# A change to a kernel

A Trainium2 kernel in raw Bass. Each change is traced through the code before it is run; then its result is given, and at the end why.

## The inputs

From the reference program:

~~~python
D_MODEL = 1024
BATCH = 1
SEQ = 256
DEPTH = 2
N_MIXERS = 2
N_A_LAYERS = (DEPTH + N_MIXERS - 1) // N_MIXERS
N_B_LAYERS = DEPTH // N_MIXERS
ATTN_HEAD_DIM = 128
ATTN_HEADS = D_MODEL // ATTN_HEAD_DIM
MOBA_BLOCK = 256
MOBA_TOPK = 3
Q_CHUNK = 128
ROPE_THETA = 10000.0
SSM_EXPAND = 2
SSM_D_INNER = SSM_EXPAND * D_MODEL
SSM_HEAD_DIM = 64
SSM_HEADS = SSM_D_INNER // SSM_HEAD_DIM
SSM_GROUPS = 8
SSM_HEADS_PER_GROUP = SSM_HEADS // SSM_GROUPS
SSM_STATE = 128
SSM_CONV = 4
SSM_CHUNK = 128
SSM_CONV_DIM = SSM_D_INNER + 2 * SSM_GROUPS * SSM_STATE
SSM_IN_DIM = SSM_D_INNER + SSM_CONV_DIM + SSM_HEADS
D_FF = 2816
EPS = 1e-6
DEPTH_2 = 1
HG_HEADS = 8
HG_DK = 128
HG_DV = D_MODEL // HG_HEADS
HG_CHUNK = 64
RET_HEADS = 8
RET_DV = D_MODEL // RET_HEADS
RET_DK = RET_DV // 2
RET_CHUNK = 128
ROPE_BASE = 10000.0
HG_Q = HG_HEADS * HG_DK
HG_V = HG_HEADS * HG_DV
RET_Q = RET_HEADS * RET_DK
RET_V = RET_HEADS * RET_DV
D_IN = sum(SPLITS)
_drawn_inputs = setup_inputs
def setup_inputs(seed=0):
    out = dict(first_inputs(seed))
    for name, value in second_inputs(seed + 1).items():
        if name != "x":
            out[name + "_2"] = value
    return out
def setup_inputs(seed=0):
    import zlib
    import numpy as np
    out = dict(_drawn_inputs(seed))
    spreads = {}
    factors = {'attn_q_norm': 4.641,
     'attn_k_norm': 5.414,
     'ssm_conv_b': 3.041,
     'norm_g_2': 6.492,
     'b_ada_2': 6.115,
     'hg_lb_logits_2': 8.0,
     'hg_norm_g_2': 8.0,
     'ret_norm_g_2': 8.0}
    for name, (base, spread) in spreads.items():
        noise = np.random.default_rng([zlib.crc32(name.encode()), seed]).standard_normal(out[name].shape)
        drawn = base * np.exp(spread * noise) if base else spread * noise
        out[name] = __import__('jax').numpy.asarray(drawn.astype(out[name].dtype))
    for name, factor in factors.items():
        out[name] = (out[name] * factor).astype(out[name].dtype)
    return out
~~~

## The kernel

This version passes the check below. Parts that the changes do not touch are left out, as marked.

~~~python
from contextlib import ExitStack
import numpy as np
import concourse.bass as bass
from concourse import mybir
F32 = mybir.dt.float32
R32 = mybir.dt.float32r
I32 = mybir.dt.int32
U32 = mybir.dt.uint32
ALU = mybir.AluOpType
ACT = mybir.ActivationFunctionType
X_AXIS = mybir.AxisListType.X
P = 128
SEQ = 256
TT = SEQ // P
D = 1024
KD = D // P
# ... lines 17 to 19 left out
EPS = 1e-6
HEADS = 8
HD = 128
SCALE = HD ** -0.5
# ... lines 24 to 27 left out
SH = 32
# ... lines 29 to 35 left out
HG_C = 64
# ... lines 37 to 98 left out
FFNS = ("ffn1_0", "ffn2_0", "ffn1_1", "ffn2_1")
FIRST_UNIT, UNITS = {}, 0
for _name, _n in STAGES:
    FIRST_UNIT[_name] = UNITS
    UNITS += _n
def place(unit, step=0, per=0):
    return unit + per * step, unit % SLOTS, unit // SLOTS + per // SLOTS * step
def build(nc, w, out):
    with ExitStack() as ctx:
        sems = {}
        def sem(name):
            if name not in sems:
                sems[name] = ctx.enter_context(nc.semaphore(name))
            return sems[name]
        counts = {}
        def in_order(engine, name):
            def order(*instructions):
                for i in instructions:
                    i.then_inc(sem(name), 1)
                counts[name] = counts.get(name, 0) + len(instructions)
                engine.wait_ge(sem(name), counts[name])
            return order
# ... lines 121 to 149 left out
        sumsq = keep("sumsq", [P, 2, TT])
        meansq = keep("meansq", [P, TT])
        rstd = keep("rstd", [P, TT])
        half_rstd_and_use = keep("half_rstd_and_use", [P, TT + 1])
        half_rstd, table_use = half_rstd_and_use[:, 0:TT], half_rstd_and_use[:, TT:TT + 1]
        neg_half = keep("neg_half", [P, 2 * SH])
        gate2 = keep("gate2", [P, D])
# ... lines 157 to 160 left out
        psum = ctx.enter_context(nc.psum_tensor("psum", [P, 8, 512], F32))
# ... lines 162 to 177 left out
        xn = norm("xn", [P, TT, D])
# ... lines 179 to 245 left out
        ada_in = zoned("pair", "ada_in", [P, 2, 3 * D])
        ada = zoned("sum", "ada", [P, 3 * D], offset=12 * D)
# ... lines 248 to 253 left out
        hg_v = zoned("value", "hg_v", [P, TT, D])
# ... lines 255 to 258 left out
        out_a = zoned("key", "out_a", [P, TT, D])
        square_a = zoned("exp", "square_a", [P, TT, D])
        ret_qk = zoned("ret_qk", "ret_qk", [P, TT, 2, D // 2])
        ret_v = zoned("ret_v", "ret_v", [P, TT, D])
# ... lines 263 to 267 left out
        out_b = zoned("exp", "out_b", [P, TT, D])
        square_b = zoned("sum", "square_b", [P, TT, D])
        gate_a = zoned("out_gate", "gate_a", [P, TT, D])
        gate_b = zoned("query", "gate_b", [P, TT, D])
        mT_hi = zoned("pair", "mT_hi", [P, KD, SEQ], R32)
        mT_lo = zoned("value", "mT_lo", [P, KD, SEQ], R32)
        scaled = zoned("key", "scaled", [P, TT, D])
        const2 = r("const2", [P, SECOND_W])
        rot = r("rot", [P, 3, RH, RHALF])
        gain_row = r("gain_row", [P, D])
        sig = r("sig", [P, TT, 512])
        lb = r("lb", [P, HEADS])
        lb_rest = r("lb_rest", [P, HEADS])
        lb_top = r("lb_top", [P, HEADS])
        lb_e = r("lb_e", [P, 2, HEADS])
        hg_last = r("hg_last", [P, HEADS, SEQ // HG_C])
# ... lines 284 to 289 stand in the diff
        def halves_of(name, k0, n0, width=512):
            src = w[name][0].rearrange("(k p) n -> p k n", p=P)
            return [(k, src[:, k0 + k:k0 + k + 2, n0:n0 + width]) for k in (0, 2)]
        def load_unit(sp, unit, halves, step=0, per=0):
            n, slot, turn = place(unit, step, per)
            if unit >= SLOTS:
                sp.wait_ge(sem("lo_ready"), n - (SLOTS - 1))
            for dst, src in halves:
                sp.dma_start(dst, src).then_inc(sem(f"landed_{slot}"), 16)
        def step_weights(part, slot):
            return part[:, slot, 0:2 * SH * KD].rearrange("p (k n) -> p k n", k=KD)
        def split_hi(act, unit, step=0, per=0):
            if unit >= UNITS:
                return
            n, slot, turn = place(unit, step, per)
            act.wait_ge(sem(f"landed_{slot}"), 16 * PARTS * (turn + 1))
            if unit >= SLOTS:
                act.wait_ge(sem("unit_used"), n - (SLOTS - 1))
            to, src = w_hi[:, slot, :], raw[:, slot, :]
            if unit == FIRST_UNIT["ssm_dt"]:
                to, src = (step_weights(part, slot)[:, :, 0:SH] for part in (w_hi, raw))
            act.activation(to, src, ACT.Copy).then_inc(sem("hi_ready"), 1)
        def split_lo(dve, unit, step=0, per=0):
            if unit >= UNITS:
                return
            n, slot, _ = place(unit, step, per)
            dve.wait_ge(sem("hi_ready"), n + 1)
            to, src, hi = w_lo[:, slot, :], raw[:, slot, :], w_hi[:, slot, :]
            if unit == FIRST_UNIT["ssm_dt"]:
                to = step_weights(w_hi, slot)[:, :, SH:2 * SH]
                src, hi = (step_weights(part, slot)[:, :, 0:SH] for part in (raw, w_hi))
            dve.tensor_tensor(to, src, hi.bitcast(F32), ALU.subtract).then_inc(sem("lo_ready"), 1)
        def raw_unit(slot):
            return raw[:, slot, :].rearrange("p (k n) -> p k n", k=4)
        def load_linear(sp, stage, name, n0, k0s, chunks):
            u = FIRST_UNIT[stage]
            for c in range(chunks):
                for k0 in k0s:
                    slot = u % SLOTS
                    load_unit(sp, u, [(raw_unit(slot)[:, k:k + 2, :], src)
                                      for k, src in halves_of(name, k0, n0 + 512 * c)])
                    u += 1
        def use_unit(pe, unit, step=0, per=0):
            n, slot, _ = place(unit, step, per)
            pe.wait_ge(sem("lo_ready"), n + 1)
            return (w_hi[:, slot, :].rearrange("p (k n) -> p k n", k=4),
                    w_lo[:, slot, :].rearrange("p (k n) -> p k n", k=4))
# ... lines 337 to 343 stand in the diff
                if ready:
# ... lines 345 to 371 stand in the diff
                tiles = [(c, psum[:, banks[c // 2], (c % 2) * SEQ:(c % 2 + 1) * SEQ], slice(c * P, (c + 1) * P))
                         for c in range(4)]
                for kk in range(4):
                    k = 4 * j + kk
                    if ready:
                        pe.wait_ge(sem(ready[0] + "_hi"), ready[1] + k + 1)
                    for c, to, cs in tiles:
                        pe.matmul(to, hi[:, kk, cs], hT_hi[:, k, :], start=k == 0 and c % 2 == 0, stop=False,
                                  skip_group_check=True)
                        pe.matmul(to, lo[:, kk, cs], hT_hi[:, k, :], start=False, stop=False, skip_group_check=True)
                for kk in range(4):
                    k = 4 * j + kk
                    if ready:
                        pe.wait_ge(sem(ready[0]), ready[1] + k + 1)
                    for c, to, cs in tiles:
                        m = pe.matmul(to, hi[:, kk, cs], hT_lo[:, k, :], start=False, stop=k == KD - 1,
                                      skip_group_check=True)
                m.then_inc(sem("unit_used"), 1)
                if j == 0 and between:
                    between()
        def turned_x_bank(n, k):
            banks = {0: (2, 3, 4, 6, 7), 2: (4, 5, 6, 7, 2), 4: (2, 7, 4, 6, 5), 5: (2, 3, 4, 5, 6), 6: (2, 5, 4, 6, 7)}.get(n, (2, 3, 4, 6, 5))
            return banks[k if k < 2 else k // 2 + 1]
        def turned_x(n, k):
            at_ = (k % 2) * SEQ if k >= 2 else 0
# ... lines 397 to 412 stand in the diff
                squares(act, n)
                act.wait_ge(sem("rstd"), rstd_count(n, 0))
                for cs in HALVES:
                    act.activation(xn[:, 0, cs], x[:, 0, cs], ACT.Copy, scale=rstd[:, 0:1]).then_inc(sem("xn_0"), 1)
            if gain:
                hT_hi_tiles(act, n, gain, range(KD))
            if deferred:
                squares(act, n)
            split_hi(act, late_unit)
        def hT_hi_tiles(act, n, gain, ks):
            for k in ks:
                act.wait_ge(sem("xT"), KD * n + last_of_bank(k) + 1)
                act.activation(hT_hi[:, k, :], turned_x(n, k), ACT.Copy, scale=col(gain[0], gain[1] + k))\
# ... lines 426 to 434 left out
        def tokenwise_norm_pool(pool, n):
            order = in_order(pool, "gpsimd_order")
            pool.wait_ge(sem("sumsq"), 4 * n + 2)
            order(pool.tensor_scalar(meansq[:, :], sumsq[:, 0, :], 1.0, EPS, ALU.mult, ALU.add))
            for t in range(TT):
                ts = slice(t, t + 1)
                pool.wait_ge(sem("sumsq"), 4 * n + 2 + t + 1)
                order(pool.tensor_tensor(meansq[:, ts], meansq[:, ts], sumsq[:, 1, ts], ALU.add))
                pool.tensor_tensor(rstd[:, ts], meansq[:, ts], neg_half[:, ts], ALU.pow).then_inc(sem("rstd"), 1)
        def norm_pool(pool, n):
            order = in_order(pool, "gpsimd_order")
            pool.wait_ge(sem("sumsq"), 4 * n + 2)
            order(pool.tensor_scalar(meansq[:, :], sumsq[:, 0, :], 1.0, EPS, ALU.mult, ALU.add))
            pool.wait_ge(sem("sumsq"), 4 * (n + 1))
            order(pool.tensor_tensor(meansq[:, :], meansq[:, :], sumsq[:, 1, :], ALU.add))
            pool.tensor_tensor(rstd[:, :], meansq[:, :], neg_half[:, 0:TT], ALU.pow).then_inc(sem("rstd"), 1)
        def ffn_norm_pool(pool, n):
            norm_pool(pool, n)
            pool.wait_ge(sem("rstd"), rstd_count(n))
            pool.tensor_scalar(half_rstd[:, :], rstd[:, :], 0.5, 0.0, ALU.mult, ALU.add).then_inc(sem("half_rstd"), 1)
        def norm_dve(dve, n, gain, deferred, units=()):
            early, late = units[:-1], units[-1:]
            if not deferred:
                dve.wait_ge(sem("rstd"), rstd_count(n, 1))
                for cs in HALVES:
                    dve.tensor_scalar(xn[:, 1, cs], x[:, 1, cs], rstd[:, 1:2], None, ALU.mult).then_inc(sem("xn_1"), 1)
            if gain:
                all_first = n in (2, 3, 5)
                hT_lo_tiles(dve, n, gain, range(KD if all_first else 4))
                for unit in early:
                    split_lo(dve, unit)
                if not all_first:
                    hT_lo_tiles(dve, n, gain, range(4, KD))
            for unit in late:
                split_lo(dve, unit)
        def second_and_third(stage):
            return FIRST_UNIT[stage] + 1, FIRST_UNIT[stage] + 2
        def norm_pe(pe, n, deferred, xn_before=0):
            if not deferred:
                pe.wait_ge(sem("x_added"), 4 * n)
# ... lines 475 to 482 left out
            for k in range(KD):
                for t in range(TT):
                    if k % 4 == 0:
                        if n:
                            pe.wait_ge(sem("x_added"), 4 * (n - 1) + 2 * (k // 4) + t + 1)
                        else:
                            pe.wait_ge(sem("x_in"), 16 * TT)
# ... lines 490 to 533 left out
        def ffn_pe(pe, f, n, before_last=None):
            done = NFC * FFNS.index(f)
            first, second_, loop, last = ffn_units(f)
            def gate_and_up(u, c, parity, step=0, per=0, ready=False):
                banks = pair_banks(parity)
                for j in range(2):
                    n_, slot, _ = place(u + j, step, per)
                    hi, lo = (part[:, slot, :].rearrange("p (k n) -> p k n", k=4) for part in (w_hi, w_lo))
# ... lines 542 to 565 left out
                    m.then_inc(sem("unit_used"), 1)
            def banks_free(c):
                pe.wait_ge(sem("ffn_hid"), done + c - 1)
            def down(u, c, parity, step=0, per=0, start=False):
# ... lines 570 to 572 left out
                hi, lo = (part[:, slot, :].rearrange("p (k n) -> p k n", k=2) for part in (w_hi, w_lo))
# ... lines 574 to 581 left out
                m.then_inc(sem("unit_used"), 1)
            def last_down(u, c):
                hi, lo = (part[:, u % SLOTS, :].rearrange("p (k n) -> p k n", k=2) for part in (w_hi, w_lo))
                pe.wait_ge(sem("lo_ready"), u + 1)
                pe.wait_ge(sem("ffn_hidT"), done + c + 1)
                for h in range(2):
                    cs = slice(512 * h, 512 * h + 512)
                    for t in range(TT):
# ... lines 590 to 595 left out
                        m.then_inc(sem("unit_used" if h and t else "down_part"), 1)
# ... lines 597 to 618 left out
        def ffn_act(act, f, n):
            done = NFC * FFNS.index(f)
            first, second_, loop, last = ffn_units(f)
            def silu(u, c, parity, step=0, per=0):
                act.wait_ge(sem("unit_used"), place(u + 1, step, per)[0] + 1)
                act.wait_ge(sem("ffn_hid"), done + c)
                for t in range(TT):
                    act.activation(silu_g[:, t, :], psum[:, pair_banks(parity)[t], 0:FC], ACT.Silu,
                                   scale=rstd[:, t:t + 1]).then_inc(sem("ffn_silu"), 1)
# ... lines 628 to 631 left out
            act.wait_ge(sem("rstd"), rstd_count(n))
# ... lines 633 to 651 left out
            act.wait_ge(sem("unit_used"), last + 3)
# ... lines 653 to 655 left out
        def ffn_dve(dve, f, before_last=None, ada=None):
# ... lines 657 to 672 left out
            def hidden_lo(c, parity):
                dve.wait_ge(sem("ffn_hidT_hi"), done + c + 1)
                hi, lo = hidT_parts[parity]
# ... lines 676 to 712 left out
            dve.wait_ge(sem("half_rstd"), FFNS.index(f) + 1)
            for h in range(2):
                cs = slice(512 * h, 512 * h + 512)
                for t in range(TT):
                    if h and t:
                        dve.wait_ge(sem("unit_used"), last + 5)
                    else:
                        dve.wait_ge(sem("down_part"), 3 * FFNS.index(f) + 2 * h + t + 1)
                    dve.scalar_tensor_tensor(x[:, t, cs], psum[:, 4 + 2 * t + h, :], half_rstd[:, t:t + 1], x[:, t, cs],
                                             ALU.mult, ALU.add).then_inc(sem("x_added"), 1)
        def start_sp(sp):
            for t in range(TT):
                sp.dma_start(x[:, t, :], w["x"][0, t * P:(t + 1) * P, :]).then_inc(sem("x_in"), 16)
# ... lines 726 to 733 left out
        def start_pool(pool):
            pool.memset(neg_half[:, :], -0.5).then_inc(sem("neg_half"), 1)
            pool.wait_ge(sem("neg_half"), 1)
# ... lines 737 to 776 left out
        def ada_dve(dve, k, piece):
# ... lines 778 to 780 left out
            else:
                dve.wait_ge(sem("ada"), ADA_PIECES * (k - 1) + piece + 1)
# ... lines 783 to 913 left out
        def attn_pe(pe):
# ... lines 915 to 925 left out
            def wo_tile(j, k, ts=range(TT)):
                n = BY_ROWS[j][1]
                hi, lo = use_unit(pe, u + j)
# ... lines 929 to 935 left out
                if k % 4 == 3:
                    m.then_inc(sem("unit_used" if t else "out_part"), 1)
# ... lines 938 to 983 left out
        def attn_act(act):
            u = FIRST_UNIT["qkv"]
            norm_act(act, 1, ("mix_norm", 0), True, u - 1 + SLOTS)
            act.wait_ge(sem("rstd"), rstd_count(1))
            for i in range(12):
# ... lines 989 to 991 left out
                if i % 2:
                    act.wait_ge(sem("unit_used"), u + i + 1)
# ... lines 994 to 998 left out
                    if c < ROPED:
# ... lines 1000 to 1002 left out
                        act.activation(qk_sq[:, :, :], to, ACT.Square).then_inc(sem("qk_sq"), 1)
# ... lines 1004 to 1018 left out
        def head_slot_act(act, slot):
# ... lines 1020 to 1037 left out
            if h is not None:
# ... lines 1039 to 1041 left out
                for t in range(TT):
                    act.activation(prob[:, h % 2, SEEN[t]], psum[:, 5, SEEN[t]], ACT.Exp,
                                   bias=bias_s[:, h, t:t + 1], scale=q_scale(h)[:, t:t + 1],
                                   accum_out=sum_s[:, h, t:t + 1]).then_inc(sem("exps"), 1)
# ... lines 1046 to 1062 left out
        def attn_dve(dve):
# ... lines 1064 to 1089 left out
            dve.wait_ge(sem("unit_used"), u + 3)
            add_half(dve, 0, pair_banks(0))
            for t in range(TT):
                if t:
                    dve.wait_ge(sem("unit_used"), u + 4)
# ... lines 1095 to 1097 left out
        def qk_norm_dve(dve, c):
# ... lines 1099 to 1103 left out
            part = SCALE ** -2 if n0 < D else 1.0
# ... lines 1105 to 1134 left out
        def low_of_o(dve, slot):
            h = head_in(slot, 3)
            if h is not None:
                dve.wait_ge(sem("oT_hi"), h + 1)
                to, hi = (o[h // 4][:, h % 4, :] for o in (oT_lo, oT_hi))
                dve.tensor_tensor(to, psum[:, 7, 0:SEQ], hi.bitcast(F32), ALU.subtract).then_inc(sem("oT"), 1)
# ... lines 1141 to 1149 left out
        def add_to_x(dve, stage, units, banks):
            u = FIRST_UNIT[stage]
            for h in range(2):
                for j in range(units - 1):
                    split_lo(dve, u + units * h + j + SLOTS)
                dve.wait_ge(sem("unit_used"), u + units * (h + 1))
# ... lines 1156 to 1158 left out
        def add_half(dve, h, banks, ts=range(TT)):
            cs = slice(512 * h, 512 * h + 512)
            for t in ts:
                dve.tensor_tensor(x[:, t, cs], psum[:, banks[t], :], x[:, t, cs], ALU.add).then_inc(sem("x_added"), 1)
# ... lines 1163 to 1189 left out
        def ssm_pe(pe):
# ... lines 1191 to 1194 left out
            def step_sizes():
# ... lines 1196 to 1200 left out
                m.then_inc(sem("unit_used"), 1)
            def turn_steps():
                pe.wait_ge(sem("head_rows"), 1)
                pe.wait_ge(sem("step_parts"), 1)
                for t in range(TT):
                    for part in range(2):
                        at_ = part * SEQ + t * P
# ... lines 1208 to 1230 left out
            def z_unit(j):
                q, k0 = j // 2, 4 * (j % 2)
# ... lines 1233 to 1236 left out
                hi, lo = use_unit(pe, FIRST_UNIT["ssm_z"] + j)
# ... lines 1238 to 1244 left out
                m.then_inc(sem("unit_used"), 1)
# ... lines 1246 to 1254 left out
            def outputs(i):
# ... lines 1256 to 1260 left out
                parts = ([(cross[:, g % 2, :, :], 0)] if t else []) + [(cum(i), t)]
# ... lines 1262 to 1268 left out
            def turn_y(q):
# ... lines 1270 to 1274 left out
                for kk in range(4):
                    k, b = 4 * q + kk, 2 + 2 * (q % 2) + kk // 2
                    for t in range(TT):
                        at_ = (kk % 2) * SEQ + t * P
# ... lines 1279 to 1311 left out
        def ssm_act(act):
# ... lines 1313 to 1316 left out
            def copy_z(q):
                act.wait_ge(sem("unit_used"), FIRST_UNIT["ssm_z"] + 2 * q + 2)
# ... lines 1319 to 1329 left out
            for c in range(CHUNKS):
                if c == DT_CHUNK:
                    act.wait_ge(sem("unit_used"), FIRST_UNIT["ssm_dt"] + 1)
# ... lines 1333 to 1347 left out
                act.wait_ge(sem("unit_used"), u + 2)
# ... lines 1349 to 1496 left out
        def ssm_dve(dve):
# ... lines 1498 to 1586 left out
            y_order = in_order(dve, "vector_order")
# ... lines 1588 to 1627 left out
            dve.wait_ge(sem("unit_used"), u + 6)
            add_half(dve, 0, OUT_BANKS[0])
            split_lo(dve, u + 6 + SLOTS)
            for t in range(TT):
                if t:
                    dve.wait_ge(sem("unit_used"), u + 8)
                else:
                    dve.wait_ge(sem("out_part"), 2)
                add_half(dve, 1, OUT_BANKS[1], (t,))
        TURNED = [0, 512, 1024, 1536]
        HG_I, HG_Z, RQ, RV, RZ, GA, GB = 2048, 3072, 4096, 5120, 6144, 7168, 8192
        CHUNKS2 = TURNED + [HG_I, HG_I + 512, RQ, RQ + 512, RV, RV + 512, HG_Z, HG_Z + 512, GA, GA + 512,
                            RZ, RZ + 512, GB, GB + 512]
# ... lines 1641 to 1646 stand in the diff
            u = FIRST_UNIT["in2"]
            for c, n0 in enumerate(CHUNKS2):
                for j in range(2):
                    n = u + 2 * c + j
# ... lines 1651 to 1660 stand in the diff
            u = FIRST_UNIT["in2"]
            def turn_m(half):
                pe.wait_ge(sem("m"), half + 1)
                for k in range(4 * half, 4 * half + 4):
                    for t in range(TT):
# ... lines 1666 to 1668 left out
            for c in range(NT):
                if c >= 2:
                    pe.wait_ge(sem("in2_out"), c - 1)
                turned_chunk(pe, u + 2 * c, pair_banks(c), ("hT", KD * 6) if c == 0 else None)
            for i in range(TICKS):
# ... lines 1674 to 1676 left out
                hi, lo = use_unit(pe, u + 2 * NT + i)
                for kk in range(4):
# ... lines 1679 to 1681 left out
                    for t in range(TT):
                        to = psum[:, pair_banks(c)[t], :]
                        a, b = hT_hi[:, k, t * P:(t + 1) * P], hT_lo[:, k, t * P:(t + 1) * P]
                        pe.matmul(to, a, hi[:, kk, :], start=k == 0, stop=False)
                        pe.matmul(to, a, lo[:, kk, :], start=False, stop=False)
                        m = pe.matmul(to, b, hi[:, kk, :], start=False, stop=k == KD - 1)
                m.then_inc(sem("unit_used"), 1)
                second_pe_tick(pe, i)
            u = FIRST_UNIT["out2"]
            for n in range(2):
# ... lines 1692 to 1700 stand in the diff
                return [(c * HG_C, c * HG_C + HG_T) for c in range(P // HG_C)]
            return [(n * HG_T, n * HG_T) for n in range(P // HG_T)]
        def level_bank(level, half):
            return 4 + 2 * half + level % 2
        def second_pe_tick(pe, i):
            level = i // 2 - 1
            if i % 2 == 0 and 0 <= level <= LEVELS:
# ... lines 1708 to 1711 left out
                for h in range(HEADS):
                    half, hh = divmod(h, 4)
                    for t in range(TT):
                        at_ = (hh * TT + t) * HG_C
                        for keys, queries in level_tiles(level):
                            col = at_ + queries % HG_C
# ... lines 1718 to 1722 left out
            if i == JOIN:
# ... lines 1724 to 1732 left out
                for h in range(HEADS):
                    for c, q in ((2, hg_q), (3, hg_pair)):
                        for rows, k in ((0, hg_pair), (1, hg_k)):
                            at_ = h % 4 * P + (c - 2) * HG_C
                            m = pe.matmul(psum[chunk(rows), 6 + h // 4, at_:at_ + HG_C],
# ... lines 1738 to 1749 left out
            if i == RET_TURN:
                pe.wait_ge(sem("out_a"), TT)
                pe.wait_ge(sem("ret_rotated"), 4)
                for j in range(RH // 2):
                    for a in range(2):
                        for t in range(TT):
                            at_ = a * SEQ + t * P
                            m = pe.transpose(psum[:, 4 + j, at_:at_ + P], ret_qk[:, t, a, j * P:(j + 1) * P], ident)
                    m.then_inc(sem("ret_turned"), 1)
            if i == RET_SCORES:
                pe.wait_ge(sem("ret_T"), 4)
                for n in range(RH * TT):
                    j, odd, t = n // 4, n // 2 % 2, n % 2
                    rows, ts = slice(odd * RDK, (odd + 1) * RDK), slice(t * P, (t + 1) * P)
                    at_ = j % 2 * SEQ + t * P
# ... lines 1765 to 1775 left out
            if i == OUT_B:
                pe.wait_ge(sem("ret_state"), 1)
                pe.wait_ge(sem("ret_q_cross"), 1)
                for t in range(TT):
                    for h in range(RH):
                        bank = psum[:, 4 + 2 * t + h % 2, h // 2 * P:(h // 2 + 1) * P]
                        m = pe.matmul(bank, ret_att[:, h * TT + t, :], ret_v[:, t, h * P:(h + 1) * P],
                                      start=h < 2, stop=t == 0, skip_group_check=True)
                    for h in range(RH if t else 0):
                        rows = slice(h % 2 * RDK, (h % 2 + 1) * RDK)
                        bank = psum[:, 4 + 2 * t + h % 2, h // 2 * P:(h // 2 + 1) * P]
# ... lines 1787 to 1789 left out
        def second_loads(act):
            act.dma_start(const2[:, :], w["second_constants"]).then_inc(sem("const2_in"), 16)
            act.dma_start(gain_row[:, :], w["hg_norm_g_2"][0].partition_broadcast(P)).then_inc(sem("gain_a_in"), 16)
        def blocks_of(ap, size):
            return ap.rearrange("p h (n b) -> p (h n) b", b=size)
        def second_act(act):
            norm_act(act, 6, None, False)
            act.wait_ge(sem("gain2"), 1)
            def modulated(k):
                act.wait_ge(sem("xT"), 6 * KD + last_of_bank(k) + 1)
                act.activation(h_tmp[:, k, :], turned_x(6, k), ACT.Identity, bias=mod_cols[:, k:k + 1],
                               scale=gain2[:, k:k + 1]).then_inc(sem("h_act"), 1)
# ... lines 1802 to 1815 left out
            def leave(c):
                act.wait_ge(sem("unit_used"), u + 2 * c + 2)
                n0, b = CHUNKS2[c], pair_banks(c)[0]
                src = psum[:, b:b + 2, :]
                cs = slice(n0 % D, n0 % D + 512)
# ... lines 1821 to 1825 left out
                elif n0 < HG_Z:
                    act.activation(hg_v[:, :, cs], src, ACT.Copy).then_inc(sem("in2_out"), 1)
                elif n0 < RQ:
                    act.activation(gate_a[:, :, cs], src, ACT.Silu).then_inc(sem("in2_out"), 1)
                elif n0 < RV:
                    act.activation(ret_qk[:, :, (n0 - RQ) // 512, :], src, ACT.Copy).then_inc(sem("in2_out"), 1)
                elif n0 < RZ:
                    act.activation(ret_v[:, :, cs], src, ACT.Copy).then_inc(sem("in2_out"), 1)
                elif n0 < GA:
                    act.wait_ge(sem("out_a_ready"), TT)
                    act.activation(gate_b[:, :, cs], src, ACT.Silu).then_inc(sem("in2_out"), 1)
                else:
                    n = 2 * (n0 >= GB) + (n0 % D) // 512
# ... lines 1839 to 1850 left out
            def hi_of_m(half):
                for k in range(4 * half, 4 * half + 4):
                    act.wait_ge(sem("m_turned"), (k | 1) + 1)
                    act.activation(mT_hi[:, k, :], psum[:, 4 + k // 2, (k % 2) * SEQ:(k % 2 + 1) * SEQ], ACT.Copy)\
                       .then_inc(sem("mT_hi"), 1)
            for i in range(TICKS):
                second_act_tick(act, i)
                if i == TICKS - 1:
                    hi_of_m(0)
                    leave(NT + i // 2)
                split_hi(act, u + 2 * NT + i + SLOTS)
                if i % 2 and i < TICKS - 1:
# ... lines 1863 to 1874 stand in the diff
                    hs = slice(4 * (s % 2), 4 * (s % 2) + 4)
                    act.wait_ge(sem("hg_diff"), 2 * (s - 1))
                    act.activation(hg_exp[:, hs, :], hg_exp[:, hs, :], ACT.Exp).then_inc(sem("hg_exp"), 1)
            if i == STEPS + 1:
# ... lines 1879 to 1896 left out
            if i == OUT_A + 1:
# ... lines 1898 to 1901 left out
                for t in range(TT):
                    act.wait_ge(sem("out_a"), TT)
                    act.activation(square_a[:, t, :], out_a[:, t, :], ACT.Square).then_inc(sem("square_a"), 1)
# ... lines 1905 to 1913 left out
            if i == OUT_B + 1:
# ... lines 1915 to 1920 left out
                for t in range(TT):
                    act.wait_ge(sem("out_b"), TT)
                    act.activation(square_b[:, t, :], out_b[:, t, :], ACT.Square).then_inc(sem("square_b"), 1)
        def second_pool(pool):
            tokenwise_norm_pool(pool, 6)
# ... lines 1926 to 1944 left out
            order = in_order(pool, "gpsimd_order")
# ... lines 1946 to 1959 left out
            for h in range(2):
                cs = slice(512 * h, 512 * (h + 1))
                pool.wait_ge(sem("gated"), h + 1)
                pool.tensor_tensor(gate_a[:, :, cs], gate_a[:, :, cs], across_tokens(gain_row[:, cs]), ALU.mult)\
# ... lines 1964 to 1973 left out
            pool.dma_start(gain_row[:, :], w["ret_norm_g_2"][0].partition_broadcast(P)).then_inc(sem("gain_in"), 16)
            pool.wait_ge(sem("gain_in"), 16)
            pool.wait_ge(sem("in2_out"), NT + 12)
            for h in range(2):
                cs = slice(512 * h, 512 * (h + 1))
                pool.tensor_tensor(gate_b[:, :, cs], gate_b[:, :, cs], across_tokens(gain_row[:, cs]), ALU.mult)\
                    .then_inc(sem("gained"), 1)
# ... lines 1981 to 1987 stand in the diff
            pool.wait_ge(sem("head_ss"), TT * (a + 1))
            order = in_order(pool, "gpsimd_order")
            order(pool.tensor_scalar(head_ms[:, a, :], head_ss[:, a, :], 1.0 / HD, EPS, ALU.mult, ALU.add))
            pool.tensor_tensor(head_rstd[:, a, :], head_ms[:, a, :], neg_half[:, 0:TT * HEADS], ALU.pow)\
                .then_inc(sem("head_rstd"), 1)
        def second_dve(dve):
            l0, l1 = col("hg_lb_logits_2", 0, HEADS), col("hg_lb_logits_2", HEADS, HEADS)
            order = in_order(dve, "vector_order")
            order(dve.tensor_tensor(lb_top[:, :], l0, l1, ALU.max))
            for n, l in enumerate((l0, l1)):
# ... lines 1998 to 2040 left out
            for i in range(TICKS):
# ... lines 2042 to 2048 left out
                split_lo(dve, u + 2 * NT + i + SLOTS)
                if i % 2 and GA <= CHUNKS2[c] < GB:
                    gate(dve, c)
                if i == TICKS - 3:
                    normed(dve, 1, out_b, None, (0,))
# ... lines 2054 to 2078 stand in the diff
               .then_inc(sem("hT"), 1)
        def gate(dve, c):
            n = 2 * (CHUNKS2[c] >= GB) + CHUNKS2[c] % D // 512
            to = (gate_b if n >= 2 else gate_a)[:, :, 512 * (n % 2):512 * (n % 2 + 1)]
            dve.wait_ge(sem("in2_out"), c + 1)
# ... lines 2084 to 2086 left out
        def lo_of_m(dve, half):
            for k in range(4 * half, 4 * half + 4):
                dve.wait_ge(sem("mT_hi"), (k | 1) + 1)
                dve.tensor_tensor(mT_lo[:, k, :], psum[:, 4 + k // 2, (k % 2) * SEQ:(k % 2 + 1) * SEQ],
                                  mT_hi[:, k, :].bitcast(F32), ALU.subtract).then_inc(sem("mT"), 1)
        def mix(dve, c, half):
            cs = slice(512 * half, 512 * (half + 1))
            gate(dve, c)
            order = in_order(dve, "vector_order")
# ... lines 2096 to 2099 left out
        def normed(dve, a, buf, other, halves=(0, 1)):
            order = in_order(dve, "vector_order")
# ... lines 2102 to 2110 left out
        def head_squares(dve, a, squares):
            for t in range(TT):
                dve.wait_ge(sem("square_" + "ab"[a]), t + 1)
                dve.tensor_reduce(head_ss[:, a, t * HEADS:(t + 1) * HEADS],
                                  squares[:, t, :].rearrange("p (h d) -> p h d", d=HD), X_AXIS, ALU.add)\
# ... lines 2116 to 2256 left out
~~~

## The check

Each version is built for the chip and then run in the instruction-level simulator with its race detector on. The run must end, and the outputs must be finite and agree with the reference within bounds. A version can fail by a data race, a semaphore race, a deadlock, NaN or inf, wrong values, a read of memory that it has not written, or a refusal by the build. The simulator fills memory that was never written with NaN and refuses most reads of bytes that still belong to an earlier tile. The race detector takes semaphore waits and drains, with what follows from them, as order. Queue order serves between TensorE's matmuls and transposes, except in the row-tile case below; on another engine it does not order a compute instruction's write after an earlier compute instruction's read, whatever the distance. It also counts as data races, when nothing orders them, two engines on one PSUM bank and 32-partition quadrant, reads included; two matmuls from different row tiles of one tiling mode into one bank and quadrant; and two Pool instructions in which different Q7 cores both read or both write the same 16 partitions, the cores being counted from each operand's start partition. A wait on an engine's compute instruction covers its earlier compute instructions. Most reads of SBUF or PSUM bytes last written under another tensor's name are refused, padding included.

## Change 1, to the kernel above

~~~diff
--- before.py
+++ after.py
@@ -284,6 +284,7 @@
         head_ss = r("head_ss", [P, 2, TT * HEADS])
         head_ms = r("head_ms", [P, 2, TT * HEADS])
         head_rstd = r("head_rstd", [P, 2, TT * HEADS])
+        last_ms = r("last_ms", [P, 4])
         def c2(name):
             a, n = SECOND[name]
             return const2[:, a:a + n]
@@ -337,7 +338,7 @@
         def pair_banks(c):
             b = 2 * (c % 2)
             return (b, b + 1)
-        def linear_unit(pe, unit, k0, tiles, a_hi, a_lo, banks, ready=None):
+        def linear_unit(pe, unit, k0, tiles, a_hi, a_lo, banks, ready=None, in_pieces=False):
             hi, lo = use_unit(pe, unit)
             for kk in range(4):
                 k = k0 + kk
@@ -345,27 +346,31 @@
                     pe.wait_ge(sem(ready[0] + "_hi"), ready[1] + k + 1)
                 for t in range(TT):
                     a = a_hi[:, k, t * P:(t + 1) * P]
-                    pe.matmul(psum[:, banks[t], :], a, hi[:, kk, :], start=k == 0, stop=False)
-                    pe.matmul(psum[:, banks[t], :], a, lo[:, kk, :], start=False, stop=False)
+                    pe.matmul(psum[:, banks[t], :], a, hi[:, kk, :], start=k == 0, stop=False,
+                              skip_group_check=in_pieces)
+                    pe.matmul(psum[:, banks[t], :], a, lo[:, kk, :], start=False, stop=False,
+                              skip_group_check=in_pieces)
             for kk in range(4):
                 k = k0 + kk
                 if ready:
                     pe.wait_ge(sem(ready[0]), ready[1] + k + 1)
                 for t in range(TT):
                     m = pe.matmul(psum[:, banks[t], :], a_lo[:, k, t * P:(t + 1) * P], hi[:, kk, :], start=False,
-                                  stop=k == tiles - 1)
+                                  stop=k == tiles - 1, skip_group_check=in_pieces)
             m.then_inc(sem("unit_used"), 1)
-        def last_by_tokens(pe, unit, tiles, a_hi, a_lo, banks, first_done):
+        def last_by_tokens(pe, unit, tiles, a_hi, a_lo, banks, first_done, pieces=1):
             hi, lo = use_unit(pe, unit)
-            for t in range(TT):
-                to = psum[:, banks[t], :]
+            for t, piece in [(0, 0)] + [(1, piece) for piece in range(pieces)]:
+                width = 512 // pieces if t else 512
+                cs = slice(width * piece, width * (piece + 1))
+                to = psum[:, banks[t], cs]
                 for kk in range(4):
                     k = tiles - 4 + kk
                     a, b = a_hi[:, k, t * P:(t + 1) * P], a_lo[:, k, t * P:(t + 1) * P]
-                    pe.matmul(to, a, hi[:, kk, :], start=False, stop=False)
-                    pe.matmul(to, a, lo[:, kk, :], start=False, stop=False)
-                    m = pe.matmul(to, b, hi[:, kk, :], start=False, stop=kk == 3)
-                m.then_inc(sem("unit_used" if t else first_done), 1)
+                    pe.matmul(to, a, hi[:, kk, cs], start=False, stop=False, skip_group_check=pieces > 1)
+                    pe.matmul(to, a, lo[:, kk, cs], start=False, stop=False, skip_group_check=pieces > 1)
+                    m = pe.matmul(to, b, hi[:, kk, cs], start=False, stop=kk == 3, skip_group_check=pieces > 1)
+                m.then_inc(sem("unit_used" if t and piece == pieces - 1 else first_done), 1)
         def turned_chunk(pe, unit, banks, ready=None, between=None):
             for j in range(2):
                 hi, lo = use_unit(pe, unit + j)
@@ -397,16 +402,15 @@
             return psum[:, turned_x_bank(n, k), at_:at_ + SEQ]
         def last_of_bank(k):
             return k if k < 2 else k | 1
-        def squares(act, n):
-            for h in range(2):
-                for t in range(TT):
-                    if n:
-                        act.wait_ge(sem("x_added"), 4 * (n - 1) + 2 * h + t + 1)
-                    else:
-                        act.wait_ge(sem("x_in"), 16 * TT)
-                    cs = slice(512 * h, 512 * (h + 1))
-                    act.activation(xn[:, t, cs], x[:, t, cs], ACT.Square, scale=D ** -0.5, accum_out=sumsq[:, h, t:t + 1])\
-                       .then_inc(sem("sumsq"), 1)
+        def squares(act, n, parts=((0, 0), (0, 1), (1, 0), (1, 1))):
+            for h, t in parts:
+                if n:
+                    act.wait_ge(sem("x_added"), 4 * (n - 1) + 2 * h + t + 1)
+                else:
+                    act.wait_ge(sem("x_in"), 16 * TT)
+                cs = slice(512 * h, 512 * (h + 1))
+                act.activation(xn[:, t, cs], x[:, t, cs], ACT.Square, scale=D ** -0.5, accum_out=sumsq[:, h, t:t + 1])\
+                   .then_inc(sem("sumsq"), 1)
         HALVES = (slice(0, D // 2), slice(D // 2, D))
         def norm_act(act, n, gain, deferred, late_unit=UNITS):
             if not deferred:
@@ -1641,6 +1645,9 @@
         NT = len(TURNED)
         TICKS = 2 * (len(CHUNKS2) - NT)
         STEPS = 2 * (LEVELS + 1)
+        LAST_PIECES = 2
+        LAST = [(0, 0, 512), (1, 0, 512), (0, 512, 512)] + [(1, 512 + 512 // LAST_PIECES * i, 512 // LAST_PIECES)
+                                                            for i in range(LAST_PIECES)]
         JOIN, OUT_A = STEPS + 3, STEPS + 4
         RET_TURN, RET_SCORES, RET_STATE, OUT_B = range(STEPS + 7, STEPS + 11)
         def second_sp(sp):
@@ -1651,10 +1658,11 @@
                     load_unit(sp, n, [(raw_unit(n % SLOTS)[:, k:k + 2, :], src)
                                       for k, src in halves_of("w_in_2", 4 * j, n0)])
             load_by_rows(sp, "out2", "w_out_2")
-            for t in range(TT):
-                sp.wait_ge(sem(f"final_{t}"), 2)
-                sp.dma_start(out[0, t * P:(t + 1) * P, :], xn[:, t, :]).then_inc(sem("stored"), 16)
-            sp.wait_ge(sem("stored"), 16 * TT)
+            sp.wait_ge(sem("final_0"), 2)
+            sp.dma_start(out[0, 0:P, :], xn[:, 0, :]).then_inc(sem("stored"), 16)
+            sp.wait_ge(sem("final_1"), 1)
+            sp.dma_start(out[0, P:SEQ, D // 2:D], xn[:, 1, D // 2:D]).then_inc(sem("stored"), 16)
+            sp.wait_ge(sem("stored"), 16 * (TT + 1))
         def second_pe(pe):
             keep_busy(pe, BUSY_BEFORE_XN)
             norm_pe(pe, 6, False, TT)
@@ -1692,9 +1700,11 @@
                 if n:
                     turn_m(n)
                 pe.wait_ge(sem("in2_out"), len(CHUNKS2) - 1 + n)
-                linear_unit(pe, u + n, 0, KD, mT_hi, mT_lo, pair_banks(n), ("mT", 0))
-            linear_unit(pe, u + 2, 4, KD, mT_hi, mT_lo, pair_banks(0), ("mT", 0))
-            last_by_tokens(pe, u + 3, KD, mT_hi, mT_lo, pair_banks(1), "down_part")
+                linear_unit(pe, u + n, 0, KD, mT_hi, mT_lo, pair_banks(n), ("mT", 0), in_pieces=n == 1)
+            for k in range(4, KD):
+                pe.wait_ge(sem("mT"), k + 1)
+            last_by_tokens(pe, u + 2, KD, mT_hi, mT_lo, pair_banks(0), "down_part")
+            last_by_tokens(pe, u + 3, KD, mT_hi, mT_lo, pair_banks(1), "down_part", LAST_PIECES)
         HG_T = HG_C // 2
         def level_tiles(level):
             if level == LEVELS:
@@ -1863,12 +1873,14 @@
                     leave(NT + i // 2)
             hi_of_m(1)
             split_hi(act, FIRST_UNIT["out2"] + SLOTS)
-            squares(act, 7)
+            squares(act, 7, [(0, 0), (0, 1), (1, 0)])
             act.wait_ge(sem("gained_x"), TT)
             for t in range(TT):
                 act.wait_ge(sem("rstd"), rstd_count(7, t))
                 act.activation(xn[:, t, 0:512], scaled[:, t, 0:512], ACT.Copy, scale=rstd[:, t:t + 1])\
-                   .then_inc(sem(f"final_{t}"), 1)
+                   .then_inc(sem("final_low" if t else "final_0"), 1)
+            act.wait_ge(sem("final_low"), 1)
+            act.dma_start(out[0, P:SEQ, 0:D // 2], xn[:, 1, 0:D // 2]).then_inc(sem("stored"), 16)
         def second_act_tick(act, i):
             if i % 2 and 1 <= i // 2 <= LEVELS:
                 for s in (i - 1, i):
@@ -1981,7 +1993,18 @@
             head_rstd_pool(pool, 1)
             pool.wait_ge(sem("gained"), 4)
             pool.dma_start(gain_row[:, :], w["final_g_2"][0].partition_broadcast(P)).then_inc(sem("gain_in"), 16)
-            tokenwise_norm_pool(pool, 7)
+            last_norm_pool(pool)
+        def last_norm_pool(pool):
+            order = in_order(pool, "gpsimd_order")
+            pool.wait_ge(sem("sumsq"), 4 * 7 + 2)
+            pool.tensor_scalar(meansq[:, :], sumsq[:, 0, :], 1.0, EPS, ALU.mult, ALU.add).then_inc(sem("last_low"), 1)
+            pool.wait_ge(sem("last_low"), 1)
+            pool.wait_ge(sem("sumsq"), 4 * 7 + 3)
+            order(pool.tensor_tensor(meansq[:, 0:1], meansq[:, 0:1], sumsq[:, 1, 0:1], ALU.add))
+            pool.tensor_tensor(rstd[:, 0:1], meansq[:, 0:1], neg_half[:, 0:1], ALU.pow).then_inc(sem("rstd"), 1)
+            pool.wait_ge(sem("last_squares"), LAST_PIECES)
+            pool.tensor_tensor(rstd[:, 1:2], last_ms[:, LAST_PIECES:LAST_PIECES + 1], neg_half[:, 0:1], ALU.pow)\
+                .then_inc(sem("rstd"), 1)
         def across_tokens(row):
             return row.unsqueeze(1).broadcast_to([P, TT, row.shape[1]])
         def head_rstd_pool(pool, a):
@@ -2054,25 +2077,40 @@
                     mix(dve, c, 0)
             lo_of_m(dve, 1)
             split_lo(dve, FIRST_UNIT["out2"] + SLOTS)
-            for h in range(2):
-                cs = slice(512 * h, 512 * (h + 1))
-                for t in range(TT):
-                    if h and not t:
-                        dve.wait_ge(sem("down_part"), 3 * len(FFNS) + 1)
+            for n, (t, a, width) in enumerate(LAST):
+                cs = slice(a, a + width)
+                if t:
+                    if n == len(LAST) - 1:
+                        dve.wait_ge(sem("unit_used"), FIRST_UNIT["out2"] + 4)
+                    elif a == 0:
+                        dve.wait_ge(sem("unit_used"), FIRST_UNIT["out2"] + 3)
                     else:
-                        dve.wait_ge(sem("unit_used"), FIRST_UNIT["out2"] + h + 3)
-                    order(dve.tensor_tensor(scaled[:, t, cs], psum[:, 2 * h + t, :], gate2[:, cs], ALU.mult))
-                    dve.tensor_tensor(x[:, t, cs], scaled[:, t, cs], x[:, t, cs], ALU.add).then_inc(sem("x_added"), 1)
-                if h == 0:
+                        dve.wait_ge(sem("down_part"), 3 * len(FFNS) + n)
+                else:
+                    dve.wait_ge(sem("down_part"), 3 * len(FFNS) + 1 + a // 512)
+                bank, at_ = pair_banks(a // 512)[t], a % 512
+                order(dve.tensor_tensor(scaled[:, t, cs], psum[:, bank, at_:at_ + width], gate2[:, cs], ALU.mult))
+                dve.tensor_tensor(x[:, t, cs], scaled[:, t, cs], x[:, t, cs], ALU.add).then_inc(sem("x_added"), 1)
+                if n == 1:
                     dve.wait_ge(sem("gain_in"), 32)
                     dve.wait_ge(sem("x_added"), 4 * 6 + 2)
-                    for t in range(TT):
-                        dve.tensor_tensor(scaled[:, t, cs], x[:, t, cs], gain_row[:, cs], ALU.mult)\
+                    for i in range(TT):
+                        dve.tensor_tensor(scaled[:, i, cs], x[:, i, cs], gain_row[:, cs], ALU.mult)\
                            .then_inc(sem("gained_x"), 1)
+                if n == 2:
+                    dve.wait_ge(sem("last_low"), 1)
+                    order(dve.tensor_copy(last_ms[:, 0:1], meansq[:, 1:2]))
+                if n >= 3:
+                    dve.wait_ge(sem("x_added"), 4 * 6 + n + 1)
+                    if n > 3:
+                        dve.wait_ge(sem("last_squares"), n - 3)
+                    dve.tensor_tensor_reduce(scaled[:, t, cs], x[:, t, cs], x[:, t, cs], 1.0 / D, last_ms[:, n - 3:n - 2],
+                                             ALU.mult, ALU.add, last_ms[:, n - 2:n - 1]).then_inc(sem("last_squares"), 1)
+            cs = HALVES[1]
             for t in range(TT):
                 dve.wait_ge(sem("rstd"), rstd_count(7, t))
                 dve.scalar_tensor_tensor(xn[:, t, cs], x[:, t, cs], rstd[:, t:t + 1], gain_row[:, cs],
-                                         ALU.mult, ALU.mult).then_inc(sem(f"final_{t}"), 1)
+                                         ALU.mult, ALU.mult).then_inc(sem("final_1" if t else "final_0"), 1)
         def second_dve_lo(dve, k):
             dve.wait_ge(sem("hT_hi"), 6 * KD + k + 1)
             dve.tensor_tensor(hT_lo[:, k, :], h_tmp[:, k, :], hT_hi[:, k, :].bitcast(F32), ALU.subtract)\
~~~

### Trace

1. The diff, hunk by hunk.
- Adds `last_ms`, [P,4] fp32, in SBUF.
- `linear_unit` gains `in_pieces`, which only feeds `skip_group_check`.
- `last_by_tokens` gains `pieces`: t=0 at full width, t=1 in column pieces, with increments on `first_done` or `unit_used`.
- `squares` takes a list of parts, touching `xn`, `sumsq` and `x_added`.
- Adds `LAST_PIECES = 2` and the list `LAST`.
- `second_sp` stores two regions (semaphores `final_0`, `final_1`, `stored`).
- `second_pe` runs units u+2 and u+3 through `last_by_tokens` (banks 0 to 3).
- `second_act` squares three parts, then issues a store (`final_low`).
- Adds `last_norm_pool` (`meansq`, `rstd`, `last_low`, `last_squares`).
- The tail of `second_dve` is rewritten (`scaled`, `x`, `last_ms`, banks 0 to 3).

2. `last_ms` adds 16 bytes per partition, so a space sum is not needed. Who writes it before each read? `tensor_copy(last_ms[:, 0:1], meansq[:, 1:2])` writes column 0 at n=2. The n=3 reduce reads column 0 and writes column 1. The n=4 reduce reads column 1 and writes column 2. Pool reads column 2 (`LAST_PIECES:LAST_PIECES + 1`). The waits between them are `order(...)`, `last_squares` >= 1 and `last_squares` >= 2. Every column read has been written and is ordered.

3. Semaphore values in the matmul tail. `FFNS` has four entries, and the old DVE wait was `3 * len(FFNS) + 1` = 13, so `down_part` stands at 12 beforehand.
- Unit u+2, `pieces=1`, loop [(0,0),(1,0)]: t=0 takes `down_part` to 13, t=1 takes `unit_used` to u+3.
- Unit u+3, `pieces=2`, loop [(0,0),(1,0),(1,1)]: t=0 gives `down_part` 14, t=1 piece 0 gives 15, piece 1 gives `unit_used` u+4.

4. `LAST` is (0,0,512), (1,0,512), (0,512,512), (1,512,256), (1,768,256). The DVE waits are:
- n=0: `down_part` >= 12+1+0 = 13.
- n=1: `unit_used` >= u+3.
- n=2: `down_part` >= 12+1+1 = 14.
- n=3: `down_part` >= 12+3 = 15.
- n=4: `unit_used` >= u+4.

Each matches the producer of its columns, so values and counts agree.

5. Do the PSUM groups still accumulate? Unit u+1 starts banks 2 and 3 with `start=k == 0` over all 512 columns, and the later matmuls use `start=False`. The 256-column pieces therefore add where the bits are set. Columns `hi[:, kk, cs]` pair with `psum[:, banks[t], cs]`. The sums come out the same as before, and group checks are skipped on these units.

6. Which banks does each side touch, and when? `pair_banks(0)` = (0,1) and `pair_banks(1)` = (2,3).
- n=0 reads bank 0 after 13; TensorE's remaining writes go to banks 1, 2 and 3.
- n=1 reads bank 1 after u+3; the remaining writes are in banks 2 and 3.
- n=2 reads bank 2 after 14; the remaining writes are in bank 3.

These three are disjoint by bank.

7. n=3: `bank, at_ = pair_banks(512 // 512)[1], 512 % 512` gives bank 3, offset 0. The DVE reads `psum[:, 3, 0:256]` on all 128 partitions after `down_part` >= 15. That increment is on the last matmul of piece 0. Piece 1 follows on TensorE: 12 matmuls into `psum[:, 3, 256:512]`, the same bank and all four quadrants.
Is anything between them? Inside `last_by_tokens`, after `hi, lo = use_unit(pe, unit)`, there is no wait in the loop, so piece 1 does not wait for the DVE read. In the other direction, does any DVE wait before the n=3 read cover piece 1? The DVE has waited for `down_part` 15, `unit_used` u+3, `last_low`, `gain_in`, `x_added` and its own order semaphore. Piece 1's completion is visible only through `unit_used` >= u+4, which is waited for at n=4, after the n=3 read. `last_low` comes from Pool after `sumsq` 30, which follows x_added 26 and hence only n=1. So the read of columns 0 to 255 and the write of columns 256 to 511 in bank 3 are unordered.
The Trainium skill's PSUM page says collisions go by bank × 32-partition quadrant, disjoint columns included, with nothing arbitrated. The check counts this as a data race, so splitting by columns does not separate the two engines.

8. Does an earlier hang keep the run from reaching this? The DVE at n=2 waits for `last_low`. Pool needs `sumsq` 30, ACT needs x_added 26, and that is n=1's increment; no cycle. PE waits for `mT` up to 8, which `lo_of_m(dve, 1)` supplies before the DVE tail. `squares(act, 7, ...)` takes `sumsq` to 31, and Pool waits for exactly 4*7+3 = 31. No deadlock.

9. Norm bytes. Pool writes `meansq` whole, then increments `last_low`; both the Pool wait and the DVE copy follow it. Pool's later write is `meansq[:, 0:1]`, while the DVE copies column 1, so the bytes are disjoint. The mean for token tile 1 is the first half plus EPS plus two 256-column sums scaled by 1/1024, which is correct. The DVE reduce overwrites `scaled[:, 1, cs]` after `x_added` >= 28 or 29, which covers the add that read it. The ACT copy reads `scaled[:, t, 0:512]`, which is other columns.

10. Stores. `final_0` gets one ACT and one DVE increment, and SP waits for 2. `final_1` gets one, from the DVE. `final_low` gets one, and ACT waits for it before its DMA. `stored` reaches 48 from three DMAs, and the only wait is for 48, the full total, so partial DMA increments cannot satisfy it early. The three regions cover the output without overlap.

11. Legality of the one new instruction form. `tensor_tensor_reduce` has fp32 SBUF inputs, both the same slice of `x` starting at partition 0, and [P,1] fp32 operands. No printed line makes it illegal; the Trainium skill does not state the builder's argument list. A refusal remains a small possibility.

12. Weighing. Counts, values, stores and initialisation close. The bank 3 overlap of step 7 stands on every schedule, because no chain of waits joins piece 1's matmuls to the n=3 read. The forecast is a data race report: TensorE writing and VectorE reading PSUM bank 3. A builder refusal of the new reduce is the only thing that could come first, and it is unlikely.

Verdict before the run: it fails with a data race (chance of passing: 4 in 100).

### Result

The version failed with a data race.

~~~text
PsumBankConflict: PSUM bank conflict (core 0): DVE READ(psum) and the earlier PE WRITE(psum) both use PSUM bank 3, partitions 0-31, and nothing orders them: the earlier instruction is PE instruction #7016 and engine DVE is only synchronized with PE instructions through #7004.
Prior Instruction I-11777 :  PE Matmult out=[dt.float32@psum_set+1792:[[4096, 128], [1, 256]]] in=[dt.float32r@w_hi_52_set+3840:[[6144, 128], [1, 256]], dt.float32r@mT_lo_160_set+1920:[[2048, 128], [1, 128]]] start_tensor_calc=False stop_tensor_calc=True tile_size=(128, 128) tile_position=(0, 0)  update:S[unit_used]++1
Current Instruction I-5023 : DVE TensorTensor wait:S[down_part]>=15 out=[dt.float32@scaled_161_set+1536:[[2048, 128], [1, 256]]] in=[dt.float32@psum_set+1536:[[4096, 128], [1, 256]], dt.float32@gate2_66_set+512:[[1024, 128], [1, 256]]] op=AluOpType.mult  update:S[vector_order]++1
~~~

## Trying a fix

Step 7 found this fault. PE instruction #7016 is piece 1 writing `psum_set+1792`, bank 3 columns 256 to 511; the DVE read at `psum_set+1536` takes columns 0 to 255 after `down_part` 15, which reaches only PE #7004. The repair must give piece 1 another bank throughout its accumulation, because waiting for `unit_used` would discard the overlap.

~~~diff
--- before.py
+++ after.py
@@ -339,5 +339,9 @@
             b = 2 * (c % 2)
             return (b, b + 1)
-        def linear_unit(pe, unit, k0, tiles, a_hi, a_lo, banks, ready=None, in_pieces=False):
+        def column_pieces(t, banks, pieces):
+            count = pieces if t else 1
+            width = 512 // count
+            return [(psum[:, banks[t + i], 0:width], slice(width * i, width * (i + 1))) for i in range(count)]
+        def linear_unit(pe, unit, k0, tiles, a_hi, a_lo, banks, ready=None, pieces=1):
             hi, lo = use_unit(pe, unit)
             for kk in range(4):
@@ -347,8 +351,7 @@
                 for t in range(TT):
                     a = a_hi[:, k, t * P:(t + 1) * P]
-                    pe.matmul(psum[:, banks[t], :], a, hi[:, kk, :], start=k == 0, stop=False,
-                              skip_group_check=in_pieces)
-                    pe.matmul(psum[:, banks[t], :], a, lo[:, kk, :], start=False, stop=False,
-                              skip_group_check=in_pieces)
+                    for to, cs in column_pieces(t, banks, pieces):
+                        pe.matmul(to, a, hi[:, kk, cs], start=k == 0, stop=False, skip_group_check=pieces > 1)
+                        pe.matmul(to, a, lo[:, kk, cs], start=False, stop=False, skip_group_check=pieces > 1)
             for kk in range(4):
                 k = k0 + kk
@@ -356,13 +359,12 @@
                     pe.wait_ge(sem(ready[0]), ready[1] + k + 1)
                 for t in range(TT):
-                    m = pe.matmul(psum[:, banks[t], :], a_lo[:, k, t * P:(t + 1) * P], hi[:, kk, :], start=False,
-                                  stop=k == tiles - 1, skip_group_check=in_pieces)
+                    for to, cs in column_pieces(t, banks, pieces):
+                        m = pe.matmul(to, a_lo[:, k, t * P:(t + 1) * P], hi[:, kk, cs], start=False,
+                                      stop=k == tiles - 1, skip_group_check=pieces > 1)
             m.then_inc(sem("unit_used"), 1)
         def last_by_tokens(pe, unit, tiles, a_hi, a_lo, banks, first_done, pieces=1):
             hi, lo = use_unit(pe, unit)
             for t, piece in [(0, 0)] + [(1, piece) for piece in range(pieces)]:
-                width = 512 // pieces if t else 512
-                cs = slice(width * piece, width * (piece + 1))
-                to = psum[:, banks[t], cs]
+                to, cs = column_pieces(t, banks, pieces)[piece]
                 for kk in range(4):
                     k = tiles - 4 + kk
@@ -1647,4 +1649,5 @@
         STEPS = 2 * (LEVELS + 1)
         LAST_PIECES = 2
+        LAST_BANKS = pair_banks(1) + tuple(range(4, 3 + LAST_PIECES))
         LAST = [(0, 0, 512), (1, 0, 512), (0, 512, 512)] + [(1, 512 + 512 // LAST_PIECES * i, 512 // LAST_PIECES)
                                                             for i in range(LAST_PIECES)]
@@ -1701,9 +1704,10 @@
                     turn_m(n)
                 pe.wait_ge(sem("in2_out"), len(CHUNKS2) - 1 + n)
-                linear_unit(pe, u + n, 0, KD, mT_hi, mT_lo, pair_banks(n), ("mT", 0), in_pieces=n == 1)
+                linear_unit(pe, u + n, 0, KD, mT_hi, mT_lo, LAST_BANKS if n else pair_banks(n), ("mT", 0),
+                            LAST_PIECES if n else 1)
             for k in range(4, KD):
                 pe.wait_ge(sem("mT"), k + 1)
             last_by_tokens(pe, u + 2, KD, mT_hi, mT_lo, pair_banks(0), "down_part")
-            last_by_tokens(pe, u + 3, KD, mT_hi, mT_lo, pair_banks(1), "down_part", LAST_PIECES)
+            last_by_tokens(pe, u + 3, KD, mT_hi, mT_lo, LAST_BANKS, "down_part", LAST_PIECES)
         HG_T = HG_C // 2
         def level_tiles(level):
@@ -2089,6 +2093,6 @@
                 else:
                     dve.wait_ge(sem("down_part"), 3 * len(FFNS) + 1 + a // 512)
-                bank, at_ = pair_banks(a // 512)[t], a % 512
-                order(dve.tensor_tensor(scaled[:, t, cs], psum[:, bank, at_:at_ + width], gate2[:, cs], ALU.mult))
+                bank = LAST_BANKS[n - 2] if n >= 3 else pair_banks(a // 512)[t]
+                order(dve.tensor_tensor(scaled[:, t, cs], psum[:, bank, 0:width], gate2[:, cs], ALU.mult))
                 dve.tensor_tensor(x[:, t, cs], scaled[:, t, cs], x[:, t, cs], ALU.add).then_inc(sem("x_added"), 1)
                 if n == 1:
~~~

Piece 0 stays in bank 3; piece 1 accumulates in bank 4 from its first matmul, so the read after `down_part` 15 meets no later write to bank 3. Unit u already waits for `mT_hi` and `mT` 4, which cover both readers of bank 4 before u+1 starts there; `turn_m(1)` uses banks 6 and 7. Semaphore counts and space are unchanged. The main risks are a left-out use of bank 4 and a second fault in the new norm tail; passing remains likely. Chance of passing: 85 in 100.

The patched version passed the check.

The pass confirms that bank 4 removes the conflict and that the new norm tail and the stores agree with the reference in the check; the patched version was not run on a chip. It is a cure: piece 1 needs no added wait and the overlap stays, at the price of bank 4 and more matmuls in unit u+1. That `turn_m(1)` uses banks 6 and 7 rests on left-out lines, though `hi_of_m(1)` reads those banks. No other printed place shows the slip.

## Why change 1 failed

The deciding rule is that two engines on one bank and quadrant need order even at disjoint columns. The check's text and the Trainium skill's PSUM page both state it. Before the change the DVE read bank 3 only after `unit_used` u+4, when all its matmuls were done.

A chip would be harmed whenever the accesses overlap: that page measured `PSUM_COLLISION` and wrong reads for a TensorE write against a VectorE read.

The trace in hindsight. The forecast was right, and step 7 decided it. Step 11 left the builder's view of `tensor_tensor_reduce` open; the failing version already reached the race detector with that call, and the patched version keeps it and passes, so it is accepted. Step 5's sums over split columns of one bank were not run to a compared output. The chains of steps 2, 4, 9 and 10 stand in the patched version, apart from the banks read, and its pass agrees with them.

To carry over. When a change splits a PSUM tile by columns so that VectorE or ScalarE can read one piece early, check that TensorE's remaining pieces write another bank, or that a wait orders them against the read: disjoint columns of one bank and quadrant still collide.
